# A change to a kernel

A Trainium2 kernel in raw Bass. Each change is traced through the code before it is run; then its result is given, and at the end why.

## The inputs

From the reference program:

~~~python
D_MODEL = 1024
BATCH = 1
SEQ = 512
DEPTH = 2
N_A_LAYERS = DEPTH // 2
N_B_LAYERS = DEPTH - N_A_LAYERS
D_SSM = D_MODEL
SSM_GROUP = 16
N_GROUPS = D_SSM // SSM_GROUP
STATE = 64
N_HEADS = 16
HEAD_DIM = 64
D_ATT = N_HEADS * HEAD_DIM
D_FF = 2816
CONV_W = 3
Q_BLOCK = 128
EPS = 1e-6
DT_MIN = 1e-3
DT_MAX = 1e-1
CTX_LEN = 256
GRID_W = 64
ROPE_BASE = 10000.0
GQA_HEADS = 8
GQA_KV_HEADS = 2
GQA_HEAD_DIM = 64
MLA_HEADS = 8
MLA_Q_RANK = 256
MLA_KV_RANK = 128
MLA_NOPE_DIM = 64
MLA_ROPE_DIM = 32
MLA_V_DIM = 64
ATTN_WIDTH = GQA_HEADS * GQA_HEAD_DIM + MLA_HEADS * MLA_V_DIM
ATTN_SPLITS = (GQA_HEADS * GQA_HEAD_DIM, GQA_KV_HEADS * GQA_HEAD_DIM, GQA_KV_HEADS * GQA_HEAD_DIM,
               MLA_Q_RANK, MLA_KV_RANK, MLA_ROPE_DIM, ATTN_WIDTH)
ATTN_IN = (GQA_HEADS + 2 * GQA_KV_HEADS) * GQA_HEAD_DIM + MLA_Q_RANK + MLA_KV_RANK + MLA_ROPE_DIM + ATTN_WIDTH
HY_WIDTH = D_MODEL
HY_ORDER = 2
HY_SHORT = 3
HY_BANDS = 16
HY_EMB = 1 + 2 * HY_BANDS
HY_FFN = 64
def setup_inputs(seed=0):
    out = dict(first_inputs(seed))
    for name, value in second_inputs(seed + 1).items():
        if name != "x":
            out[name + "_2"] = value
    return out
def setup_inputs(seed=0):
    import zlib
    import numpy as np
    out = dict(_drawn_inputs(seed))
    spreads = {}
    factors = {'norm_mix': 5.403,
     'norm_ffn': 2.794,
     'norm_kv': 5.363,
     'norm_final': 2.871,
     'ssm_a_re': 8.0,
     'ssm_b_re': 3.208,
     'ssm_b_im': 3.172,
     'ssm_c_re': 3.218,
     'ssm_c_im': 3.164,
     'ffn_conv_b': 8.0,
     'ctx_2': 3.129,
     'ada_b_2': 4.483,
     'norm_w_2': 4.952,
     'attn_q_norm_2': 8.0,
     'attn_k_norm_2': 8.0,
     'mla_q_norm_2': 8.0,
     'mla_kv_norm_2': 8.0,
     'hy_conv_b_2': 21.495,
     'hy_ffn_b1_2': 4.393,
     'hy_ffn_b2_2': 3.472,
     'hy_freq_2': 8.0}
    for name, (base, spread) in spreads.items():
        noise = np.random.default_rng([zlib.crc32(name.encode()), seed]).standard_normal(out[name].shape)
        drawn = base * np.exp(spread * noise) if base else spread * noise
        out[name] = __import__('jax').numpy.asarray(drawn.astype(out[name].dtype))
    for name, factor in factors.items():
        out[name] = (out[name] * factor).astype(out[name].dtype)
    return out
~~~

## The kernel

This version passes the check below. Parts that the changes do not touch are left out, as marked.

~~~python
from contextlib import ExitStack
import numpy as np
import concourse.bass as bass
from concourse import mybir
ALU = mybir.AluOpType
ACT = mybir.ActivationFunctionType
AX = mybir.AxisListType
F32 = mybir.dt.float32
F32R = mybir.dt.float32r
P = 128
D = 1024
KT = D // P
L = 512
LC = 256
LA = LC + L
F = 2816
FT = F // P
G, GS, ST = 64, 16, 64
GH = G // 2
# ... lines 20 to 46 left out
def build(nc, A, out):
    ctx = ExitStack()
    with ctx:
# ... lines 50 to 56 left out
        sq = sb("sq", 4 * L)
        rms = sb("rms", L)
# ... lines 59 to 62 left out
        with nc.sbuf_tensor("Hb", [P, KT * L], F32) as Hb, nc.sbuf_tensor("ring", [P, SLOTS * PANEL], F32) as ring, \
                nc.sbuf_tensor("big", [P, BIG], F32) as big:
# ... lines 65 to 78 left out
        def mat(n):
            return mats[:, MATS[n] * P:(MATS[n] + 1) * P]
# ... lines 81 to 86 left out
        S = {n: sem(n) for n in (
            "consts_in", "x_in0", "x_in1", "x_in2", "x_in3", "ssm_in", "sq_ready", "sq_used", "h_ready", "x_ready",
            "dve_step", "act_step", "pool_step", "ssm_par_act", "ba_ready", "pw_ready", "hid_one", "d_in", "ada_in0",
            "ada_in1", "w_hi", "w_lo", "w_read", "h_raw", "yt_hi", "h_hi", "h_lo", "gate_hi", "ada_step",
            "ada_sums", "masks_ready", "ca_ready", "bbz_ready", "x_states", "k_diag", "t_zero", "t_in0", "t_in_pool0", "t_in1", "t_in_pool1", "t_in2", "t_in_pool2", "t_in3", "t_in_pool3",
            "conv_base", "silu_ready", "ln_ready", "sp_raw", "cum_done", "s_lat",
# ... lines 93 to 106 left out
        def take(pe, key, bank=None, n=1, release=None):
            if bank is None:
                bank = turn[0] % 8
                turn[0] += 1
            for r in {last_release[b] for b in range(bank, bank + n)} - {None}:
                pe.wait_ge(*r)
            filled[bank] += 1
            if release is None:
                freed[bank] += 1
                release = (bank_free[bank], freed[bank])
            for b in range(bank, bank + n):
                last_release[b] = release
            assert key not in tile, key
            tile[key] = (bank, filled[bank], release)
            return psum[:, bank:bank + n, :] if n > 1 else psum[:, bank, :]
        def ps(key, n=1):
            b = tile[key][0]
            return psum[:, b:b + n, :] if n > 1 else psum[:, b, :]
        def full(key):
            return bank_full[tile[key][0]], tile[key][1]
        def free(key):
            return tile[key][2]
        def fills(ins, key):
            ins.then_inc(bank_full[tile[key][0]], 1)
# ... lines 131 to 177 left out
        def split_buf(name, k):
            return sq[:, (2 + k % 2) * L:(3 + k % 2) * L] if name == "nw1" else scr[:, (k % 4) * L:(k % 4 + 1) * L]
        NW1_ROWS = ((0, 1, 2), (3, 4, 5), (6, 7))
        SPLIT_AT = {n: KT * i for i, n in enumerate(("ffn0", "kv", "mix1", "ffn1", "nw1"))}
# ... lines 182 to 191 left out
        def bigv(at, w):
            return big[:, at:at + w]
        P1, P2, XS, CAO = 0, 8192, 16384, 20544
        BA = bigv(P1, 8192).rearrange("p (r g m) -> p r g m", r=2, g=GH)
        T = bigv(P1, 8192).rearrange("p (f q j g h) -> p f q j g h", f=2, q=2, j=CH, g=GH // 2)
        BT = bigv(P2, 8192).rearrange("p (r g m) -> p r g m", r=2, g=GH)
        KA = bigv(P2 + 4096, 4096).rearrange("p (q j g h) -> p q j g h", q=2, j=CH, g=GH // 2)
        BLOCKS, SIZE = 4, NC_ // 4
        AP = ring[:, 3 * PANEL:3 * PANEL + 2048].rearrange("p (a j r g) -> p a j r g", a=2, j=SIZE, r=2)
        LOCAL = bigv(P2 + 1536, 512).rearrange("p (a b r g) -> p a b r g", a=2, b=BLOCKS, r=2)
        ADDED = [bigv(P2 + 2048 + 960 * i, 960).rearrange("p (j r g) -> p j r g", j=SIZE - 1, r=2) for i in range(2)]
        TURNED = bigv(P2, 192).rearrange("p (b r g) -> p b r g", b=BLOCKS - 1, r=2)
        BBZ = ring[:, 2 * PANEL:3 * PANEL].rearrange("p (r g h) -> p r g h", r=2, g=GH)
        YTM = bigv(P2, 4096).rearrange("p (j n) -> p j n", j=CH)
        UTM = bigv(XS, 4096).rearrange("p (g j h) -> p g j h", g=G, j=4)
        U = Hb[:, :].rearrange("p (g c) -> p g c", g=G)
        XST = bigv(XS, 65 * 64).rearrange("p (c r g) -> p c r g", c=65, r=2)
        CAR = bigv(CAO, 4608).rearrange("p (g j h) -> p g j h", g=GH, j=9)
        CAI = bigv(CAO + 4608, 4608).rearrange("p (g j h) -> p g j h", g=GH, j=9)
        BB = sq[:, 0:1024].rearrange("p (r g h) -> p r g h", r=2, g=GH)
        PW = sq[:, 1024:1600].rearrange("p (r j g) -> p r j g", r=2, j=9)
        RTMP = sq[:, 1600:1728].rearrange("p (a r g) -> p a r g", a=2, r=2)
        A8 = sq[:, 1728:1856].rearrange("p (a r g) -> p a r g", a=2, r=2)
        CC = scr[:, 0:1024].rearrange("p (r g h) -> p r g h", r=2, g=GH)
# ... lines 216 to 221 stand in the diff
        SM = small[:, :].rearrange("p (a g) -> p a g", g=32)
        HHI, HLO = (h[:, :].rearrange("p (k t) -> p k t", k=KT) for h in (h_hi, h_lo))
        FHI = f_hi[:, :].rearrange("p (k t) -> p k t", k=FT)
        FLO_T = f_lo[:, :].rearrange("p (k t) -> p k t", k=FT)
        LATE_HI, LATE_LO = (f_lo[:, at:at + KT * L].rearrange("p (k t) -> p k t", k=KT) for at in (3072, 3072 + KT * L))
        H_PARTS = {"ffn0": (LATE_HI, LATE_LO), "kv": (LATE_HI, LATE_LO), "mix1": (HHI, HLO), "ffn1": (HHI, HLO),
                   "nw1": (HHI, HLO), "wo2": (HHI, HLO),
# ... lines 229 to 237 left out
        R = rms[:, 0:L]
# ... lines 239 to 248 left out
        def ada_weights(j):
            v = (ffn_buf[:, 4 * L:4 * L + HALF], sq[:, 0:HALF])[j % 2] if ada_beside_up(j) else \
                ffn_buf[:, (j % 2) * HALF:(j % 2 + 1) * HALF]
            return v.rearrange("p (k n) -> p k n", k=KT)
        def ada_sums(j):
            v = sq[:, HALF:2 * HALF] if ada_beside_up(j) else ffn_buf[:, 2 * HALF:3 * HALF]
# ... lines 255 to 260 left out
        KQ = [v[:, 3 * L:4 * L] for v in (scr, sq)]
        def half(h):
            return slice(64 * (h % 2), 64 * (h % 2) + 64)
        ZW = 1280
        ZAT = (0, 512, 1024, 896)
        LN_ = [scr[:, 0:ZW], sq[:, 0:ZW]]
# ... lines 267 to 284 left out
        PR = [sq[:, 0:LA], sq[:, LA:2 * LA], bigv(4096 + 4 * LA, LA)]
# ... lines 286 to 296 left out
        KPE = Hb[:, 0:LA]
# ... lines 298 to 301 left out
        ZT = sq[:, :].rearrange("p (s n) -> p s n", s=4)
# ... lines 303 to 312 left out
        SILU_G = (rms[:, 0:L], sq[:, 0:L])
# ... lines 314 to 319 left out
        FSUM = [sq[:, 512 * i:512 * i + 512] for i in range(2)]
# ... lines 321 to 326 left out
        HID = (sq[:, 0:512], bigv(28672, 512))
# ... lines 328 to 384 left out
        def _(pe):
            n_sq = [0]
            nh = [0]
            def keep_clock(n, bank=None):
                b = turn[0] % 8 if bank is None else bank
                if n and last_release[b]:
                    pe.wait_ge(*last_release[b])
                for _ in range(n):
                    pe.matmul(psum[:, b, 0:256], mat("ident"), mats[:, 0:256], start=True, stop=True)
            def sum_product(o, w, v, first, last):
                for j in range(4):
                    i = pe.matmul(o[32 * j:32 * j + 32, 0:P], w, v[:, j * P:(j + 1) * P], start=first, stop=last,
                                  skip_group_check=True)
                return i
            def sums_before(name):
                o = take(pe, ("norm", name))
                pe.wait_ge(S["sq_sum"], sq_sums(name, KT - 2))
                ones = SUM_COLS[:, KT, :] if name == "nw0" else mat("ones")[:, 0:32]
# ... lines 403 to 405 left out
            def sums_last(name):
                pe.wait_ge(S["sq_ready"], SUMMED[name] + KT)
                n_sq[0] = SUMMED[name] + KT
                w = SUM_COLS[:, KT - 1, :] if name == "nw0" else mat("ones")[:, 0:32]
                fills(sum_product(ps(("norm", name)), w, sq_of(name, KT - 1), False, True), ("norm", name))
            def factor(name):
                def mid(t):
# ... lines 413 to 415 left out
                    if t == 1:
                        if name == "kv":
                            o = take(pe, ("rc", name))
                            pe.wait_ge(S["rn_ready"], WIDE_NORMS.index(name) + 1)
                            fills(pe.transpose(o[:, 0:P], rows_of(name), mat("ident")), ("rc", name))
                        spread(name)
                return mid
            def norm(name):
                src, n, m, _ = norm_src(name)
                o = take(pe, ("norm", name))
                for k in range(len(src)):
                    pe.wait_ge(S["sq_ready"], n_sq[0] + 1)
                    n_sq[0] += 1
                    if name in WIDE_NORMS:
                        for j in range(n // P):
                            i = pe.matmul(o[32 * j:32 * j + 32, 0:P], mat("ones")[:, 0:32],
                                          sq_of(name, k)[:, j * P:(j + 1) * P], start=k == 0, stop=k == len(src) - 1, skip_group_check=True)
                    else:
                        i = pe.matmul(o[:, 0:n], mat(m), sq[:, (k % 4) * L:(k % 4) * L + n], start=k == 0,
# ... lines 435 to 437 left out
                fills(i, ("norm", name))
                if name in WIDE_NORMS and name not in ("mix0", "ctx", "nw1"):
                    spread(name)
            def spread(name):
                key, r, n = ("rb", name), R_RELEASE.get(name), norm_src(name)[1]
                keep_clock(3 if name == "final2" else 0)
                o = take(pe, key, release=r and (S[r[0]], r[1]))
                pe.wait_ge(S["rn_ready"], WIDE_NORMS.index("nw0" if name == "final" else name) + 1)
                for j in range(n // P):
                    at = 32 * j + 16 * (name == "nw0")
                    pick = mat("ident")[0:n // 4, at:at + 1].broadcast_to([n // 4, P])
                    i = pe.matmul(o[:, j * P:(j + 1) * P], pick, rows_of(name), start=True, stop=True)
                fills(i, key)
            def x_release(base, m):
                return None if base is None else (S["x_ready"], base + m + 1)
            def lin(name, w, nb, src, kts=KT, wait=None, n=L, ms=2, x_base=None, beside=None):
                for p_ in range(nb):
                    s, wp = panel(pe, w[p_][:, :], kts)
                    for m in range(ms):
                        key = (name, ms * p_ + m)
                        o = take(pe, key, release=x_release(x_base, ms * p_ + m))
# ... lines 459 to 463 left out
                        fills(i, key)
# ... lines 465 to 469 left out
            for nb in range(4):
                s, wp = panel(pe, A["ssm_w_in"][nb][:, :], KT)
                for jt in range(2):
                    key = ("u", nb, jt)
                    o = take(pe, key, bank=(2 + 2 * nb + jt) % 4)
                    for jj in range(2):
                        for k in range(KT):
                            if nb == 0 and jt == 0 and jj == 0:
                                h_wait(k)
                            t0 = (2 * jt + jj) * P
                            i = pe.matmul(o[:, jj * 256:jj * 256 + 256], H[:, k, t0:t0 + P], wp[:, k, :],
                                          start=k == 0, stop=k == KT - 1)
                    fills(i, key)
                    if nb == 0 and jt == 0:
                        pe.wait_ge(S["consts_in"], 16)
                        norm("mix0")
                    if (nb, jt) == (1, 0):
                        o = take(pe, ("rb", "mix0"), bank=1)
                        pe.wait_ge(S["rn_ready"], 1)
# ... lines 489 to 508 stand in the diff
                o = take(pe, key)
                for i_ in range(4):
# ... lines 511 to 524 stand in the diff
                            c0 = (r * 4 + g_) * 64
                            i = pe.matmul(o[gh * 64:gh * 64 + 64, c0:c0 + 64],
                                          BT[:, r, 4 * t + g_, gh * 64:gh * 64 + 64],
                                          U[:, gh * GH + 4 * t + g_, :], start=True, stop=True)
                fills(i, key)
            for t in range(8):
                key = ("K", t)
                o = take(pe, key)
                if t == 0:
                    pe.wait_ge(S["ca_ready"], 1)
                    pe.wait_ge(S["bbz_ready"], 3)
                for g_ in range(4):
                    for r, ca in enumerate((CAR, CAI)):
                        i = pe.matmul(o[0:32, g_ * P:(g_ + 1) * P], BBZ[:, r, 4 * t + g_, :],
                                      ca[:, 4 * t + g_, 0:8, :].rearrange("p j h -> p (j h)"), start=r == 0, stop=r == 1)
                fills(i, key)
            tiles = [take(pe, ("Y", t)) for t in range(8)]
            for q in range(2):
                for gh in range(2):
                    pe.wait_ge(S[f"t_in{2 * q + gh}"], 64)
                    pe.wait_ge(S[f"t_in_pool{2 * q + gh}"], 64)
                    for t in range(4 * q, 4 * q + 4):
# ... lines 547 to 559 stand in the diff
                fills(i, ("Y", t))
            for m in range(8):
                key = ("YT", m)
                h0, ci = (m // 4) * 64, m % 4
                o = take(pe, key)
                if m == 0:
                    for t in range(8):
                        pe.wait_ge(*free(("Y", t)))
                for jo in range(CH):
                    i = pe.transpose(o[:, jo * 64:jo * 64 + 64], YTM[h0:h0 + 64, jo, ci * P:(ci + 1) * P],
                                     mat("ident")[h0:h0 + 64, h0:h0 + 64])
                fills(i, key)
            def lin_split(key_of, w, tiles, hi_wait, lo_wait, beside=None, x_base=None, h=(HHI, HLO), mid=None, row_last=False):
                h_of, l_of = [(lambda k, v=v: v[k] if isinstance(v, list) else v[:, k, :]) for v in h]
                for t in range(tiles):
                    key = key_of(t)
                    o = take(pe, key, release=x_release(x_base, t))
# ... lines 577 to 588 left out
                    fills(i, key)
# ... lines 590 to 602 left out
            def ada_turn(j):
                key = ("ada", j)
                o = take(pe, key)
                pe.wait_ge(S["ada_sums"], j + 1)
                for v in range(1 + (j < 24)):
                    i = pe.transpose(o[:, v * P:(v + 1) * P], ada_sums(j)[:, v, :], mat("ident"))
                fills(i, key)
            def ffn(l):
# ... lines 611 to 615 left out
                for m in range(KT):
                    key = (f"down{l}", m)
                    o = take(pe, key, release=x_release(8 + 16 * l, m))
                    for kc in range(3):
# ... lines 620 to 631 left out
                        else:
                            fills(i, key)
# ... lines 634 to 643 left out
            for c in range(2):
                tiles = [take(pe, ("v", c, t)) for t in range(4)]
                for q in range(4):
                    hi, lo = half_panel(pe, A["kv_v"][4 * c + q][:, :], KT)
                    hi, lo = (w.rearrange("p k n -> p (k n)").rearrange("p (k n) -> p k n", k=2) for w in (hi, lo))
                    for t in range(4):
                        for k in range(2):
                            kk, tok = 2 * q + k, slice(t * P, (t + 1) * P)
# ... lines 652 to 654 left out
                        if q == 3:
                            fills(i, ("v", c, t))
# ... lines 657 to 911 left out
            def filter_norm(u):
# ... lines 913 to 917 left out
                fills(i, key)
            def filters(u):
                for d, t in FILTERS:
                    key = ("f", u, d, t)
                    o = take(pe, key)
# ... lines 923 to 926 left out
                    fills(i, key)
# ... lines 928 to 933 left out
            for u in range(4):
                if u < 3:
                    filters(u + 1)
                for f in range(2):
                    for a, (tab, par) in enumerate(((FWDC, 0), (FWDC, 1), (FWDS, 0), (FWDS, 1))):
                        key = ("fs", u, f, a)
                        o = take(pe, key)
# ... lines 941 to 945 left out
                        fills(i, key)
                if u < 3:
                    filter_norm(u)
            def z_turn(o_, hf):
                for t in range(4):
                    key = ("zt", o_, hf, t)
                    o = take(pe, key)
                    for c in range(4):
                        k = 4 * hf + c
# ... lines 955 to 957 left out
                        i = pe.transpose(o[:, c * P:(c + 1) * P], Z0[:, k, p0:p0 + 255:2], mat("ident"))
                    fills(i, key)
            def z_spectrum(o_, hf, f):
                u = 4 * o_ + 2 * hf + f
                for a, (tab, par) in enumerate(((FWDC, 0), (FWDC, 1), (FWDS, 0), (FWDS, 1))):
                    key = ("sp", u, a)
                    o = take(pe, key)
                    for t in range(2):
                        if f == 0 and a in (0, 1):
                            pe.wait_ge(*free(("zt", o_, hf, 2 * par + t)))
                        i = pe.matmul(o, tab[:, 2 * par + t, f * P:(f + 1) * P],
                                      ZT[:, 2 * par + t, :], start=t == 0, stop=t == 1)
                    fills(i, key)
            def z_back(o_, hf):
                keys = [("y", o_, 4 * hf + c) for c in range(4)]
                for f in range(2):
                    for c in range(4):
                        if f == 0:
                            take(pe, keys[c])
                        o = ps(keys[c])
                        if c == 0:
                            pe.wait_ge(S["yw"], 2 * (2 * o_ + hf) + f + 1)
                        for par in range(2):
                            for q, tab in enumerate((INVC, INVS)):
# ... lines 982 to 984 left out
                        if f:
                            fills(i, keys[c])
# ... lines 987 to 1011 left out
        def _(sp):
            def put(dst, src, s):
                sp.dma_start(dst, src).then_inc(S[s], 16)
            put(SM[:, 0:3, :], A["ssm_a"][:, :, :], "ssm_in")
            put(cols[:, :], A["cols"][:, :], "cols_in")
            for i in range(2):
                put(X[:, 2 * i:2 * i + 2, :], A["x"][:, 2 * i:2 * i + 2, :], f"x_in{i}")
            for n, (src, dst, landed, after) in enumerate(loads):
                if n == 1:
                    for i in range(2, 4):
                        put(X[:, 2 * i:2 * i + 2, :], A["x"][:, 2 * i:2 * i + 2, :], f"x_in{i}")
                    put(BRAW[:, :, :, :], A["ssm_b"][:, :, :, :], "bc_in")
# ... lines 1024 to 1030 stand in the diff
                            for j in range(0, CH, 2):
                                put(T[16 * j:16 * j + 16, hf, q, j:CH, :, :], KA[16 * hf:16 * hf + 16, q, 0:CH - j, :, :],
                                    f"t_in{2 * q + hf}")
                if n == spectra_at[0]:
                    for u in range(8):
                        sp.wait_ge(S["spec_used"], u + 1)
                        put(spec[u // 4, (u // 2) % 2, u % 2], SPO[:, :], "spec_out")
                for w in after:
                    sp.wait_ge(*w)
                sp.dma_start(dst, src).then_inc(landed, 16)
            for i in range(4):
                sp.wait_ge(S["out_done"], 2 * i + 2)
                put(out[:, 2 * i:2 * i + 2, :], X[:, 2 * i:2 * i + 2, :], "result_out")
            sp.wait_ge(S["result_out"], 64)
        @block.scalar
        def _(act):
            steps = [0]
            def step(i):
                i.then_inc(S["act_step"], 1)
                steps[0] += 1
            def own():
                act.wait_ge(S["act_step"], steps[0])
            n_used, n_x = [0], [0]
            def norm(name, ready=None, then=None, mid=None):
# ... lines 1055 to 1059 left out
                for k, s in enumerate(src):
# ... lines 1061 to 1064 left out
                    act.activation(sq[:, (k % 4) * L:(k % 4) * L + n], s, ACT.Square).then_inc(S["sq_ready"], 1)
# ... lines 1066 to 1074 left out
                else:
                    dst, o = rms[:, 0:n], ps(("norm", name))[:, 0:n]
# ... lines 1077 to 1082 left out
            def evac(key, dst, src=None, func=ACT.Copy, **kw):
                act.wait_ge(*full(key))
                frees(act.activation(dst, ps(key) if src is None else src, func, **kw), key)
# ... lines 1086 to 1136 left out
            act.wait_ge(S["dve_step"], 1)
# ... lines 1138 to 1142 left out
            for nb in range(4):
                for jt in range(2):
                    key = ("u", nb, jt)
                    act.wait_ge(*full(key))
                    if nb == 0 and jt == 0:
                        act.wait_ge(*free(("rb", "mix0")))
                    for jj in range(2):
                        v = ps(key)[:, jj * 256:jj * 256 + 256].rearrange("p (g h) -> p g h", g=16)
                        i = act.activation(UTM[:, 16 * nb:16 * nb + 16, 2 * jt + jj, :], v, ACT.Copy,
                                           scale=R4[:, 2 * jt + jj:2 * jt + jj + 1])
                        if jj:
                            frees(i, key)
# ... lines 1155 to 1165 stand in the diff
                if t == 0:
                    act.wait_ge(*full(("U", 7)))
                frees(act.activation(XST[:, 1:65, :, 4 * t:4 * t + 4].rearrange("p c r g -> p r g c"),
                                     ps(key).rearrange("p (r g c) -> p r g c", r=2, g=4), ACT.Copy), key)
            for t in range(8):
                evac(("K", t), KA[0:32, t // 4, :, 4 * (t % 4):4 * (t % 4) + 4, :].rearrange("p j g h -> p g j h"),
                     src=ps(("K", t))[0:32, :].rearrange("p (g j h) -> p g j h", g=4, j=CH))
# ... lines 1173 to 1184 left out
            for m in range(8):
# ... lines 1186 to 1190 left out
                evac(("glu", 2 * m + 1), scr[:, (m % 2) * L:(m % 2 + 1) * L], func=ACT.Sigmoid)
# ... lines 1192 to 1321 left out
            def small_squares(i):
# ... lines 1323 to 1327 left out
                for k, s in enumerate(src):
                    act.activation(sq[:, k * L:k * L + n], s, ACT.Square).then_inc(S["sq_ready"], 1)
# ... lines 1330 to 1426 left out
            def spectrum_odd(u, f):
                act.wait_ge(S["spec_used"], 2 * u + f)
                for a in (1, 3):
                    evac(("fs", u, f, a), scr[:, (a // 2) * 512:(a // 2) * 512 + 512])
# ... lines 1431 to 1448 left out
            def z_turn(o_, hf):
                if 2 * o_ + hf:
                    act.wait_ge(*full(("sp", 4 * o_ + 2 * hf - 1, 3)))
                for t in range(4):
                    evac(("zt", o_, hf, t), ZT[:, t, :])
            def z_odd(u):
                if u:
                    act.wait_ge(S["cs_ready"], 2 * u)
                    act.wait_ge(*free(("sp", u - 1, 0)))
                    act.wait_ge(*free(("sp", u - 1, 2)))
                for a, i in ((1, 0), (3, 1)):
                    evac(("sp", u, a), OCS[:, i, :])
            def z_skip(o_, hf):
                act.wait_ge(*full(("zt", o_, hf, 3)))
                for k in range(4 * hf, 4 * hf + 4):
# ... lines 1464 to 1468 left out
            for n in range(32):
# ... lines 1470 to 1476 left out
                else:
                    if t >= 2:
                        act.wait_ge(S["gate2"], t - 1)
                    if t == 1:
                        act.wait_ge(*full(("sp", 7, 3)))
                    if t:
                        z_hi(t - 1)
                    evac(("zg", t), SILU_G[t % 2], func=ACT.Silu)
# ... lines 1485 to 1500 left out
        def _(pool):
            steps = [0]
            def step(i):
                i.then_inc(S["pool_step"], 1)
                steps[0] += 1
            def own():
                pool.wait_ge(S["pool_step"], steps[0])
            pool.wait_ge(S["bc_in"], 32)
            pool.wait_ge(S["pw_ready"], 1)
            for j in range(9):
                wr, wi = (PW[:, r, j, :].rearrange("p (g a) -> p g a", a=1).broadcast_to([P, GH, GS]) for r in range(2))
                cr, ci = CC[:, 0, :, :], CC[:, 1, :, :]
                step(pool.tensor_tensor(CAR[:, :, j, :], cr, wr, ALU.mult))
                step(pool.tensor_tensor(CT[:, 0, :, :], ci, wi, ALU.mult))
                own()
                step(pool.tensor_tensor(CAR[:, :, j, :], CAR[:, :, j, :], CT[:, 0, :, :], ALU.subtract))
                step(pool.tensor_tensor(CAI[:, :, j, :], cr, wi, ALU.mult))
                own()
                step(pool.tensor_tensor(CT[:, 1, :, :], ci, wr, ALU.mult))
                own()
                step(pool.tensor_tensor(CAI[:, :, j, :], CAI[:, :, j, :], CT[:, 1, :, :], ALU.add))
            own()
            for hf in range(2):
# ... lines 1524 to 1530 stand in the diff
            own()
            dg = CT[0:32, 0, :, :]
            pool.tensor_tensor(dg, eye.rearrange("p (a h) -> p a h", a=1).broadcast_to([32, GH, GS]),
                               scr[0:32, 0:GH].rearrange("p (g a) -> p g a", a=1).broadcast_to([32, GH, GS]), ALU.mult) \
                .then_inc(S["k_diag"], 1)
            pool.wait_ge(S["k_diag"], 1)
            for q in range(2):
                for t in range(4 * q, 4 * q + 4):
# ... lines 1539 to 1542 left out
                for hf in range(2):
                    for j in range(1, CH, 2):
                        pool.dma_start(T[16 * j:16 * j + 16, hf, q, j:CH, :, :], KA[16 * hf:16 * hf + 16, q, 0:CH - j, :, :]) \
                            .then_inc(S[f"t_in_pool{2 * q + hf}"], 16)
# ... lines 1547 to 1616 left out
            for a in range(2):
                own_, other = slice(64 * a, 64 * a + 64), slice(64 - 64 * a, 128 - 64 * a)
# ... lines 1619 to 1621 left out
            for t in range(4):
                for a in range(2):
                    own_, other = slice(64 * a, 64 * a + 64), slice(64 - 64 * a, 128 - 64 * a)
# ... lines 1625 to 1649 left out
            for u in range(4):
# ... lines 1651 to 1664 left out
                pool.sem_inc(S["abs_sum"], 1)
# ... lines 1666 to 1668 left out
        def _(dve):
            steps = [0]
            def step(i):
                i.then_inc(S["dve_step"], 1)
                steps[0] += 1
            def own():
                dve.wait_ge(S["dve_step"], steps[0])
# ... lines 1676 to 1688 left out
            def norm(name, gain, dst, shift=None, sig="h_ready"):
                src, n, _, _ = norm_src(name)
                r = inv_rms(name)
                for k, s in enumerate(src):
                    if shift is None:
                        STT(dst(k), s, gain(k), r, ALU.mult, ALU.mult).then_inc(S[sig], 1)
                    else:
                        step(STT(dst(k), s, gain(k), r, ALU.mult, ALU.mult))
                        if k:
                            dve.wait_ge(S["dve_step"], steps[0] - 1)
# ... lines 1699 to 1730 left out
            dve.sem_inc(S["arg_ready"], 1)
# ... lines 1732 to 1756 left out
            dve.sem_inc(S["pw_ready"], 1)
# ... lines 1758 to 1776 left out
            def bh(v):
                return v.rearrange("p (g a) -> p g a", a=1).broadcast_to([P, GH, GS])
# ... lines 1779 to 1791 left out
            for q, (s_, r_) in enumerate(((0, 0), (0, 0), (1, 1), (1, 1))):
# ... lines 1793 to 1804 left out
            dve.sem_inc(S["ba_ready"], 1)
            dve.wait_ge(S["consts_in"], 16)
            dve.tensor_copy(masks[:, 0, :], mat("ident")).then_inc(S["masks_ready"], 1)
            dve.tensor_copy(masks[:, 1, :], mat("later")).then_inc(S["masks_ready"], 1)
# ... lines 1809 to 1811 left out
            for hf in range(2):
                rr = slice(64 * hf, 64 * hf + 64)
                dve.tensor_copy(BBZ[rr, :, :, 16 * hf:16 * hf + 16].rearrange("p r g h -> p (r g) h"),
                                BB[rr, :, :, :].rearrange("p r g h -> p (r g) h")).then_inc(S["bbz_ready"], 1)
            for r_ in range(2):
                step(dve.tensor_copy(AP[:, r_, 0, 0, :], PW[:, r_, 8, :]))
            own()
            for w in (1, 2, 4, 8):
                lo, hi = slice(0, w), slice(w, 2 * w)
                re, im = AP[:, 0, :, 0, :], AP[:, 1, :, 0, :]
                p0, p1 = AP[:, 0, 0:w, 1, :], AP[:, 1, 0:w, 1, :]
# ... lines 1823 to 1830 left out
            for s_ in range(2):
                step(TS(AP[:, s_, :, 1, :], AP[:, s_, :, 0, :], -1.0 if s_ else 1.0, None, ALU.mult))
            dve.wait_ge(*full(("U", 7)))
            step(dve.memset(XST[:, 0, :, :], 0.0))
            for t in range(8):
                dve.wait_ge(*free(("V", t)))
            def first_power(a, n):
                return AP[:, a, 0, :, :].rearrange("p r g -> p (r g)").rearrange("p (b n) -> p b n", b=1) \
                    .broadcast_to([P, n, 64]).rearrange("p b (r g) -> p b r g", r=2)
            for j in range(1, SIZE):
                own()
                before, x = XST[:, j - 1:64:SIZE, :, :], XST[:, j:64:SIZE, :, :]
                step(TT(LOCAL[:, 0], before, first_power(0, BLOCKS), ALU.mult))
                step(TT(LOCAL[:, 1], before[:, :, ::-1, :], first_power(1, BLOCKS), ALU.mult))
                dve.wait_ge(S["dve_step"], steps[0] - 1)
                step(TT(x, x, LOCAL[:, 0], ALU.add))
                own()
                step(TT(x, x, LOCAL[:, 1], ALU.add))
            for b in range(1, BLOCKS):
                own()
                last, x = XST[:, SIZE * b - 1, :, :], XST[:, SIZE * b + SIZE - 1, :, :]
                step(TT(LOCAL[:, 0, 0], last, AP[:, 0, SIZE - 1, :, :], ALU.mult))
                step(TT(LOCAL[:, 1, 0], last[:, ::-1, :], AP[:, 1, SIZE - 1, :, :], ALU.mult))
                step(dve.tensor_copy(TURNED[:, b - 1], last[:, ::-1, :]))
                dve.wait_ge(S["dve_step"], steps[0] - 2)
# ... lines 1856 to 1876 stand in the diff
            for m in range(8):
                key = ("YT", m)
                dve.wait_ge(*full(key))
                dve.wait_ge(S["yt_hi"], m + 1)
                frees(TT(HLO[:, m, :].rearrange("p (c j) -> p j c", j=CH), ps(key).rearrange("p (j c) -> p j c", j=CH),
                         HHI[:, m, :].bitcast(F32).rearrange("p (c j) -> p j c", j=CH), ALU.subtract), key)
            def add_square(name, k):
# ... lines 1884 to 1970 left out
            def ada_finish():
                for j in range(48):
                    dve.wait_ge(*free(("ada", j)))
                for l in range(2):
                    n = 2 - l
                    av = ada[:, 48 * l:48 * l + 48].rearrange("p (m c) -> p m c", c=2)
                    bv = cols[:, COLS[f"adab{l}"]:COLS[f"adab{l}"] + 24].rearrange("p (m a) -> p m a", a=1) \
                        .broadcast_to([P, 24, n])
                    nv = cols[:, COLS[f"nw{l}"]:COLS[f"nw{l}"] + 8].rearrange("p (m a) -> p m a", a=1) \
                        .broadcast_to([P, 8, n])
# ... lines 1981 to 2123 left out
            dve.tensor_copy(NEGTRI, mat("negtri")).then_inc(S["neg_ready"], 1)
            dve.tensor_copy(NEGONES, mat("negones")).then_inc(S["neg_ready"], 1)
            for h in range(HEADS + 3):
                if h < HEADS:
                    for q, (lo, hi) in enumerate(SP_PARTS):
                        n = 2 * h + q + 1
                        dve.wait_ge(S["ln_ready"], n)
                        z, sp = z_of(h).rearrange("p b n -> p (b n)")[:, lo:hi], LN_[h % 2][:, lo:hi]
                        STT(sp, z, 0.0, sp, ALU.max, ALU.add).then_inc(S["sp_raw"], 1)
# ... lines 2133 to 2135 left out
                        dve.tensor_copy(SPH[:, lo:hi], sp).then_inc(S["sp_hi"], 1)
                        dve.wait_ge(S["sp_hi"], n)
                        TT(SPL[:, lo:hi], sp, SPH[:, lo:hi].bitcast(F32), ALU.subtract).then_inc(S["sp_lo"], 1)
# ... lines 2139 to 2186 left out
            def rope_queries(g):
                turned = scr[:, g * L:(g + 1) * L]
# ... lines 2189 to 2194 left out
                TT(QPE[g], QPE[g], turned, ALU.add).then_inc(S["roped"], 1)
            def rope_key():
                k_, turned = KPE[64:96, LC:LA], scr[64:96, 0:L]
# ... lines 2198 to 2201 left out
                TT(k_, k_, turned, ALU.add).then_inc(S["kpe_ready"], 1)
# ... lines 2203 to 2210 left out
            def sm_inv(n):
# ... lines 2212 to 2217 left out
                TS(DIAG[:, n % 8, :], mat("ident"), inv, None, ALU.mult).then_inc(S["diag"], 1)
# ... lines 2219 to 2290 left out
            def filter_norm(u):
# ... lines 2292 to 2294 left out
                if u:
                    dve.wait_ge(S["dve_step"], inv_step[0])
# ... lines 2297 to 2323 left out
            for u in range(4):
                if u < 3:
                    decay(u + 1)
                for f in range(2):
# ... lines 2328 to 2343 left out
                    dve.sem_inc(S["spec_used"], 1)
# ... lines 2345 to 2361 left out
            def z_products(u):
# ... lines 2363 to 2366 left out
                dve.wait_ge(*free(("sp", u, 0)))
                dve.wait_ge(*free(("sp", u, 2)))
# ... lines 2369 to 2375 left out
            def z_sums(u, after):
# ... lines 2377 to 2379 left out
                dve.wait_ge(S["dve_step"], after[0])
                step(TT(pr, pr, pq, ALU.subtract))
                real = steps[0]
                dve.wait_ge(S["dve_step"], after[1])
# ... lines 2384 to 2389 left out
                dve.wait_ge(S["dve_step"], real)
                step(TT(YW[:, f, 0, :], pr[:, 0], pr[:, 1], ALU.add))
                step(TT(YW[:, f, 1, :], pr[:, 0], pr[:, 1], ALU.subtract))
                dve.wait_ge(S["dve_step"], imag)
# ... lines 2394 to 2396 left out
                dve.sem_inc(S["yw"], 1)
# ... lines 2398 to 2575 left out
~~~

## The check

Each version is built for the chip and then run in the instruction-level simulator with its race detector on. The run must end, and the outputs must be finite and agree with the reference within bounds. A version can fail by a data race, a semaphore race, a deadlock, NaN or inf, wrong values, a read of memory that it has not written, or a refusal by the build. The simulator fills memory that was never written with NaN and refuses most reads of bytes that still belong to an earlier tile.

## Change 1, to the kernel above

~~~diff
--- before.py
+++ after.py
@@ -216,6 +216,8 @@
         CT = scr[:, 1024:2048].rearrange("p (r g h) -> p r g h", r=2, g=GH)
         BRAW = bigv(P2, 1024).rearrange("p (r g h) -> p r g h", r=2, g=GH)
         PTMP = bigv(P2 + 1024, 256).rearrange("p (r a g) -> p r a g", r=2, a=4)
+        BT_ORDER = [8 * r + t for t in range(8) for r in range(2)]
+        U_ORDER = [4 * r + t for t in range(4) for r in range(2)]
         BB_PS = psum[:, 4:6, :].rearrange("p r (g h) -> p r g h", g=GH)
         BTMP = psum[:, 6:8, :].rearrange("p r (g h) -> p r g h", g=GH)
         R4 = small[:, 632:636]
@@ -489,20 +491,7 @@
                         fills(pe.transpose(o[:, 0:P], rows_of("mix0"), mat("ident")), ("rb", "mix0"))
                 panel_done(s, full(key))
             nh[0] += 8
-            for t in range(8):
-                key = ("U", t)
-                if t == 0:
-                    for nb in range(4):
-                        for jt in range(2):
-                            pe.wait_ge(*free(("u", nb, jt)))
-                o = take(pe, key, bank=t % 4)
-                for g_ in range(8):
-                    for jp in range(2):
-                        i = pe.matmul(o[jp * 64:jp * 64 + 64, g_ * 64:g_ * 64 + 64],
-                                      UTM[:, 8 * t + g_, :, :].rearrange("p j h -> p (j h)"), mat("ident")[:, jp:P:2],
-                                      start=True, stop=True)
-                fills(i, key)
-            for t in range(16):
+            for t in BT_ORDER:
                 key = ("bt", t)
                 if t == 0:
                     pe.wait_ge(S["ba_ready"], 1)
@@ -511,14 +500,27 @@
                     r, g = t // 8, (t % 8) * 4 + i_
                     i = pe.transpose(o[:, i_ * P:(i_ + 1) * P], BA[:, r, g, :], mat("ident"))
                 fills(i, key)
+            for t in U_ORDER:
+                key = ("U", t)
+                if t == 0:
+                    for nb in range(4):
+                        for jt in range(2):
+                            pe.wait_ge(*free(("u", nb, jt)))
+                o = take(pe, key)
+                for g_ in range(8):
+                    for jp in range(2):
+                        i = pe.matmul(o[jp * 64:jp * 64 + 64, g_ * 64:g_ * 64 + 64],
+                                      UTM[:, 8 * t + g_, :, :].rearrange("p j h -> p (j h)"), mat("ident")[:, jp:P:2],
+                                      start=True, stop=True)
+                fills(i, key)
             for t in range(8):
                 key = ("V", t)
                 o = take(pe, key)
-                if t == 0:
-                    for q in range(8):
-                        pe.wait_ge(*free(("U", q)))
-                    for q in range(16):
-                        pe.wait_ge(*free(("bt", q)))
+                if t % 2 == 0:
+                    pe.wait_ge(*free(("U", t // 2)))
+                    pe.wait_ge(*free(("U", 4 + t // 2)))
+                pe.wait_ge(*free(("bt", t)))
+                pe.wait_ge(*free(("bt", 8 + t)))
                 for r in range(2):
                     for g_ in range(4):
                         for gh in range(2):
@@ -547,13 +549,14 @@
                         for g_ in range(4):
                             pe.matmul(tiles[t][gh * 64:gh * 64 + 64, g_ * P:(g_ + 1) * P], U[:, gh * GH + 4 * t + g_, :],
                                       T[:, gh, q, :, 4 * (t % 4) + g_, :], start=g_ == 0, stop=False, skip_group_check=True)
-            pe.wait_ge(S["x_states"], 1)
             for t in range(8):
+                if t % 4 == 0:
+                    pe.wait_ge(S["x_states"], t // 4 + 1)
                 for g_ in range(4):
                     gi = 4 * t + g_
-                    for gh in range(2):
-                        h0 = gh * 64
-                        for r, ca in enumerate((CAR, CAI)):
+                    for r, ca in enumerate((CAR, CAI)):
+                        for gh in range(2):
+                            h0 = gh * 64
                             i = pe.matmul(tiles[t][h0:h0 + 64, g_ * P:(g_ + 1) * P], XST[h0:h0 + 64, 0:64, r, gi],
                                           ca[h0:h0 + 64, gi, 1:9, :].rearrange("p j h -> p (j h)"),
                                           start=False, stop=r == 1, skip_group_check=True)
@@ -1024,7 +1027,7 @@
                     put(CC[:, :, :, :], A["ssm_c"][:, :, :, :], "bc_in")
                     put(mats[:, :], A["mats"][:, :], "consts_in")
                 if n == lags_at[0]:
-                    sp.wait_ge(S["t_zero"], 1)
+                    sp.wait_ge(S["t_zero"], 8)
                     for q in range(2):
                         sp.wait_ge(S["k_diag"], 2 + q)
                         for hf in range(2):
@@ -1155,11 +1158,13 @@
                         else:
                             step(i)
                             own()
-            for t in range(8):
-                evac(("U", t), U[:, 8 * t:8 * t + 8, :].rearrange("p g c -> p (g c)"))
-            for t in range(16):
+            for t in BT_ORDER:
                 r, g = t // 8, (t % 8) * 4
                 evac(("bt", t), BT[:, r, g:g + 4, :].rearrange("p g m -> p (g m)"), scale=1.0 - 2.0 * r)
+            for t in U_ORDER:
+                if t == 0:
+                    act.wait_ge(*full(("u", 3, 1)))
+                evac(("U", t), U[:, 8 * t:8 * t + 8, :].rearrange("p g c -> p (g c)"))
             for t in range(8):
                 key = ("V", t)
                 act.wait_ge(*full(key))
@@ -1524,7 +1529,9 @@
                 pool.dma_start(scr[16 * hf:16 * hf + 16, 0:GH], A["ssm_d"][:, hf * GH:(hf + 1) * GH]).then_inc(S["d_in"], 16)
             pool.sem_inc(S["ca_ready"], 1)
             pool.wait_ge(*full(("bt", 15)))
-            pool.memset(bigv(P1, 8192), 0.0).then_inc(S["t_zero"], 1)
+            for i in range(8):
+                pool.memset(bigv(P1 + 1024 * i, 1024), 0.0).then_inc(S["t_zero"], 1)
+            pool.wait_ge(S["t_zero"], 8)
             pool.wait_ge(S["d_in"], 32)
             eye = scr[0:32, 64:80]
             step(pool.tensor_tensor(eye, mat("ident")[0:32, 0:16], mat("ident")[0:32, 16:32], ALU.add))
@@ -1856,21 +1863,21 @@
                 step(TT(x, x, LOCAL[:, 0, 0], ALU.add))
                 own()
                 step(TT(x, x, LOCAL[:, 1, 0], ALU.add))
-            for b in range(1, BLOCKS):
-                last = XST[:, SIZE * b - 1, :, :].rearrange("p r g -> p (r g)")
-                turned = TURNED[:, b - 1, :, :].rearrange("p r g -> p (r g)")
-                x = XST[:, SIZE * b:SIZE * b + SIZE - 1, :, :].rearrange("p j r g -> p j (r g)")
-                own()
-                for a, v in enumerate((last, turned)):
-                    step(TT(ADDED[a].rearrange("p j r g -> p j (r g)"),
-                            AP[:, a, 0:SIZE - 1, :, :].rearrange("p j r g -> p j (r g)"),
-                            v.rearrange("p (j n) -> p j n", j=1).broadcast_to([P, SIZE - 1, 64]), ALU.mult))
-                dve.wait_ge(S["dve_step"], steps[0] - 1)
-                step(TT(x, x, ADDED[0].rearrange("p j r g -> p j (r g)"), ALU.add))
-                own()
-                step(TT(x, x, ADDED[1].rearrange("p j r g -> p j (r g)"), ALU.add))
-            own()
-            dve.sem_inc(S["x_states"], 1)
+            for hf in range(2):
+                gs = slice(16 * hf, 16 * hf + 16)
+                for b in range(1, BLOCKS):
+                    last, turned = XST[:, SIZE * b - 1, :, gs], TURNED[:, b - 1, :, gs]
+                    x = XST[:, SIZE * b:SIZE * b + SIZE - 1, :, gs]
+                    own()
+                    for a, v in enumerate((last, turned)):
+                        step(TT(ADDED[a][:, :, :, gs], AP[:, a, 0:SIZE - 1, :, gs],
+                                v.rearrange("p (j r) g -> p j r g", j=1).broadcast_to([P, SIZE - 1, 2, 16]), ALU.mult))
+                    dve.wait_ge(S["dve_step"], steps[0] - 1)
+                    step(TT(x, x, ADDED[0][:, :, :, gs], ALU.add))
+                    own()
+                    step(TT(x, x, ADDED[1][:, :, :, gs], ALU.add))
+                own()
+                dve.sem_inc(S["x_states"], 1)
             def adac(l, part, k, c=0):
                 o = 48 * l + (8 * part + k) * 2 + c
                 return ada[:, o:o + 1]
~~~

### Trace

1. Hunks in order.
 - Two order lists: `BT_ORDER` = 0,8,1,9,…,7,15 and `U_ORDER` = 0,4,1,5,2,6,3,7.
 - PE: the `U` loop moves after `bt`; `U` takes turn banks instead of `t % 4`; the `V` loop waits per group.
 - PE, Y: `x_states` is waited for as 1 at t=0 and 2 at t=4; the `r` and `gh` loops swap.
 - SP: `t_zero` is awaited at 8.
 - ACT: evacuations follow the new orders, with one added `full(("u", 3, 1))` wait.
 - Pool: the memset of P1 becomes eight pieces plus a wait.
 - DVE: the carry pass over `XST`, `ADDED`, `TURNED` and `AP` splits into two halves of 16 groups, with two `x_states` increments.

2. Do the bank counters still pair up? PE fills `bt` 0,8,…,15, then `U` 0,4,…,7, then `V` 0..7, and ACT evacuates in exactly that sequence, so each bank's fill and release numbers stay in order. The eight extra turn-bank takes advance `turn[0]` by 8, which is 0 modulo 8, so later banks keep their numbers.

3. Could `bt`, now issued earlier, hit banks 4 to 7 while DVE uses `BB_PS` and `BTMP` there? The first trip is t=0, so `pe.wait_ge(S["ba_ready"], 1)` still precedes every `bt` take. `U`, which formerly stayed in banks 0 to 3, now follows that same wait in PE program order. The banks holding `u` are protected by `take`, which waits for `last_release`.

4. Is anything lost by moving `U`? The waits on `free(("u", nb, jt))` moved with it, and t=0 is first in `U_ORDER`. `UTM` is therefore complete before the first `U` matmul. `U` lives in `Hb`, which the `u` matmuls read as `H`. ACT writes it only after `full(("U", 0))` and after `full(("u", 3, 1))`, and the Trainium skill's TensorE page says matmuls start and complete in program order.

5. `V` waits, by hand.
 - t=0 reads `BT` groups 0..3 for both r, which come from `bt` 0 and 8. It reads `U` groups 0..3 and 32..35, which come from tiles 0 and 4. All four are awaited.
 - t=3 reads `BT` 12..15 (`bt` 3 and 11) and `U` 12..15 and 44..47 (tiles 1 and 5). The tiles were awaited at t=2.
 - t=7 reads `U` 28..31 and 60..63, tiles 3 and 7, awaited at t=6.
 Every operand has its release.

6. Which tile is last matters for other waiters. `XST` at 16384..20543 overlays `UTM` at 16384..20479. ACT's first `V` evacuation and DVE's memset wait for `full(("U", 7))`; 7 ends `U_ORDER`. Pool waits for `full(("bt", 15))` before clearing `BA`; 15 ends `BT_ORDER`. Both are still sound.

7. Pool pieces: 8 × 1024 columns is 8192, the whole of P1. SP waits for 8, and Pool waits for 8 before continuing to its own DMAs into `T`. All increments come from one engine and the wait is the total. The DMA counts `t_in` and `t_in_pool` remain 4 × 16 = 64.

8. DVE operands: with `SIZE` = 16, `ADDED[a][:, :, :, gs]`, `AP[:, a, 0:15, :, gs]` and the broadcast value all have shape [P, 15, 2, 16], three free dimensions. The arithmetic is group-wise, so splitting g into 0..15 and 16..31 keeps values. The end element of a block, `SIZE * b + 15`, is not rewritten, so `last` is stable.

9. Y accumulation: the `q` loop's first matmul (g_=0) clears the bits for each `gh` half; later matmuls use `start=False`. Each region still gets r=0 then r=1, so swapping the loops leaves the same sums.

10. Does the early `x_states` release expose `XST`? Y tiles 0..3 read gi 0..15, finished by the first half, whose `own()` precedes `sem_inc`. The second half writes gi 16..31. These are disjoint bytes, and t=4 waits for 2.

11. Does the early release expose anything else? After the value 1, PE finishes tile 0 and `fills(i, ("Y", t))` signals it, while DVE still runs hf=1. That half reads `TURNED` and writes and reads `ADDED`. `TURNED` is P2..P2+191; `ADDED` is P2+2048..P2+3967. `YTM = bigv(P2, 4096)` is P2..P2+4095 and covers both.

12. Who writes `YTM`? PE transposes it into `YT` after waiting for `free(("Y", t))`, so the Y evacuation is its producer. The DVE code runs from the second `sem_inc` through `adac` straight to the `YT` loop, with no Y evacuation between. GpSimd cannot touch PSUM, as the Trainium skill's PSUM page says. That leaves ACT, in lines 1173 to 1184, which sit between the K evacuations and the glu loop. Those lines are left out, and the diff does not alter them.

13. Addresses: `YTM` is 8 j × 512 columns, and tile t holds 4 groups × 8 j × 16 h over two halves, which fits 64 columns of each j. The exact layout is unseen. With that natural layout, Y tile 0 goes to P2+512j..+63. At j=0 that is P2..P2+63, exactly `TURNED[:, 0]`, whose second half DVE reads at hf=1, b=1. At j=4 it is P2+2048..2111, the start of `ADDED[0]`.

14. What orders them? Before, one `x_states` value came after all DVE work, so any filled Y implied `ADDED` and `TURNED` were dead. Now `full(("Y", 0))` implies only the first half. Later DVE steps do not wait for ACT or PE until `YT`. ACT's preceding waits, `full(("K", t))` and `full(("V", t))`, concern earlier work and say nothing about hf=1. An unseen wait for `full(("Y", 7))` before the first Y evacuation would close it, since tile 7 follows `x_states` 2. No printed line supplies one, and the old code had no need for it in this region.

15. Weighing: reordering, bank turns, the split memset and operand shapes all hold. The split of `x_states` removes the only printed order between DVE's scratch in P2 and the Y evacuation into `YTM`. The forecast is a data race in SBUF between ACT and DVE, reported before any wrong value reaches an output. The remaining doubt is the unprinted ACT lines.

Verdict before the run: it fails with a data race (chance of passing: 27 in 100).

### Result

The version failed with a data race.

~~~text
RaceCondition: Single-core race (core 0)
WRITE(big) without proper synchronization with prior op READ(big) which is DVE instruction #251, but this WRITE is only synchronized with DVE instructions through #244.
Prior Instruction I-15532 : DVE TensorTensor wait:S[dve_step]>=234 out=[dt.float32@big_set+18448:[[29760, 128], [32, 30], [1, 16]]] in=[dt.float32@big_set+18448:[[29760, 128], [32, 30], [1, 16]], dt.float32@big_set+10256:[[29760, 128], [32, 30], [1, 16]]] op=AluOpType.add  update:S[dve_step]++1
Current Instruction I-11622 : ACT Activation wait:S[bank_full1]>=9 out=[dt.float32@big_set+8192:[[29760, 128], [16, 4], [512, 8], [1, 16]]] in=[dt.float32@psum_set+512:[[4096, 128], [1, 512]], 0, 1, 0] func=ActivationFunctionType.Gelu_apprx_tanh  update:S[bank_free1]++1
~~~

## Trying a fix

Steps 13 and 14 found it: DVE #251 reads `ADDED[0]` from 10256 (`P2` + 2064: hf=1), with `XST` at 18448 giving b=2. ACT's Gelu writes tile 0 at 8192, covered only through #244. ACT needs the second `x_states` before `YTM`; PE can keep its early start.

~~~diff
--- before.py
+++ after.py
@@ -1176,4 +1176,6 @@
                 evac(("K", t), KA[0:32, t // 4, :, 4 * (t % 4):4 * (t % 4) + 4, :].rearrange("p j g h -> p g j h"),
                      src=ps(("K", t))[0:32, :].rearrange("p (g j h) -> p g j h", g=4, j=CH))
+                if t == 7:
+                    act.wait_ge(S["x_states"], 2)
             for t in range(8):
                 key = ("Y", t)
~~~

After its last K evacuation ACT waits for both halves, so every later write to `YTM` follows all reads of `ADDED` and `TURNED`. The printed carry pass waits for V and its own steps, not for K or Y, so no deadlock is expected. The remaining risk is an unprinted consumer that still takes `x_states` 1 as the end of the whole pass, for example a load over `AP` in `ring`. A pass is likely. Chance of passing: 83 in 100.

The patched version passed the check.

The pass confirms that ACT's writes needed the second `x_states`, and that the wait causes no deadlock in the simulator; the patched version was not run on a chip. The patch cures the fault: with the layout of step 13, the tiles of the first half all land on `ADDED`, so each of them needs the wait. The patch's context lines show the `Y` loop right after the K loop, but the body of that loop and any other user of `x_states` are left out, and the try rested on them. It gives up ACT's Y evacuation during hf=1; PE's early start stays.

## Why change 1 failed

A semaphore value orders only what its producer had finished, or had waited for, before raising it. The Trainium skill's architecture page says that engines run in parallel and synchronise only through semaphores, so a full Y bank passes on to ACT no more of DVE's work than PE had waited for. Before the change, the single increment followed all the carry work and protected the scratch. On a chip DVE could thus add Gelu outputs into the states; the failing version was not run on one.

The trace in hindsight. Steps 11, 13 and 14 decided it, and step 13's addresses agree with the printed strides of 512 and 16.

Steps 12 to 14 leaned on the left-out ACT lines, both for ACT as writer and for the layout. The message confirms ACT as writer and the strides for the tile it shows. It also settles step 14's doubt, since no wait for the last Y tile protects that write. The `TURNED` overlap in step 13 is not the pair named, but it follows from the same overlay; the wait in the patched version covers that buffer too.

To carry over. When one completion signal is split into an early and a late one, check every scratch buffer the producer still uses after the early signal against whatever the released consumers, and the engines behind them, overwrite, as well as the data being handed over.
